# A change to a kernel

A Trainium2 kernel in raw Bass. Each change is traced through the code before it is run; then its result is given, and at the end why.

## The inputs

From the reference program:

~~~python
D_MODEL = 1024
BATCH = 1
SEQ = 256
DEPTH = 2
MLA_HEADS = 6
MLA_Q_RANK = 384
MLA_KV_RANK = 256
MLA_NOPE = 64
MLA_ROPE = 32
MLA_QK = MLA_NOPE + MLA_ROPE
MLA_V = 64
DIFF_HEADS = 4
DIFF_QK = 64
DIFF_V = 2 * DIFF_QK
GQA_HEADS = 6
GQA_KV_HEADS = 2
GQA_GROUP = GQA_HEADS // GQA_KV_HEADS
GQA_DIM = 64
GRID_W = 64
Q_BLOCK = 128
ROPE_THETA = 10000.0
EPS = 1e-6
FFN_HIDDEN = -(-(8 * D_MODEL) // (3 * 256)) * 256
IN_SIZES = [
    MLA_Q_RANK, MLA_KV_RANK, MLA_ROPE,
    DIFF_HEADS * 2 * DIFF_QK, DIFF_HEADS * 2 * DIFF_QK, DIFF_HEADS * DIFF_V,
    GQA_HEADS * GQA_DIM, GQA_KV_HEADS * GQA_DIM, GQA_KV_HEADS * GQA_DIM,
]
IN_WIDTH = sum(IN_SIZES)
IN_OFFSETS = [int(v) for v in np.cumsum(IN_SIZES)[:-1]]
MIX_WIDTH = MLA_HEADS * MLA_V + DIFF_HEADS * DIFF_V + GQA_HEADS * GQA_DIM
POOL_GROUPS = 4
POOL_WINDOWS = (2, 4, 8, 16)
POOL_WIDTH = 3 * D_MODEL // 8
POOL_GROUP_DIM = POOL_WIDTH // POOL_GROUPS
CONV_WIDTH = 3 * D_MODEL // 8
HEAD_DIM = 64
CONV_K = 3
def setup_inputs(seed=0):
    out = dict(first_inputs(seed))
    for name, value in second_inputs(seed + 1).items():
        if name != "x":
            out[name + "_2"] = value
    return out
def setup_inputs(seed=0):
    import zlib
    import numpy as np
    out = dict(_drawn_inputs(seed))
    spreads = {}
    factors = {'mla_q_norm': 8.0,
     'mla_kv_norm': 8.0,
     'mla_q_gain': 8.0,
     'mla_k_gain': 8.0,
     'diff_q_gain': 2.79,
     'diff_out_gain': 2.895,
     'gqa_q_gain': 8.0,
     'gqa_k_gain': 8.0,
     'norm_mix_pre_2': 3.499,
     'norm_mix_post_2': 5.174,
     'pool_scale_2': 4.071,
     'norm_mem_pre_2': 5.235,
     'norm_mem_post_2': 5.22,
     'norm_memkv_2': 3.581,
     'norm_ffn_pre_2': 3.696,
     'norm_ffn_post_2': 5.362}
    for name, (base, spread) in spreads.items():
        noise = np.random.default_rng([zlib.crc32(name.encode()), seed]).standard_normal(out[name].shape)
        drawn = base * np.exp(spread * noise) if base else spread * noise
        out[name] = __import__('jax').numpy.asarray(drawn.astype(out[name].dtype))
    for name, factor in factors.items():
        out[name] = (out[name] * factor).astype(out[name].dtype)
    return out
~~~

## The kernel

This version passes the check below. Parts that the changes do not touch are left out, as marked.

~~~python
import math
from contextlib import ExitStack
import numpy as np
import concourse.bass as bass
from concourse import mybir
F32 = mybir.dt.float32
F32R = mybir.dt.float32r
I32 = mybir.dt.int32
ALU = mybir.AluOpType
ACT = mybir.ActivationFunctionType
AX = mybir.AxisListType
P = 128
DM = 1024
T = 256
QT = T // P
DEPTH = 2
KD = DM // P
EPS = 1e-6
PAIR = 2 * T
MLA_H, MLA_QR, MLA_KVR, NOPE, ROPE, MLA_V = 6, 384, 256, 64, 32, 64
MLA_QK = NOPE + ROPE
DIF_H, DIF_D = 4, 64
# ... lines 23 to 42 left out
DH, DHD = 4, 64
AW = NG * DH * DHD
ROT = DHD // 4
MEM_H, MEM_D = 4, DM // 8
# ... lines 47 to 51 left out
CHUNK = 12 * P
RAW = 5
SPLIT = 4
BANKS = 3
# ... lines 56 to 107 left out
    at, n = {}, 0
    for k, a in cols.items():
        at[k] = (n, n + a.shape[1])
        n += a.shape[1]
    return at, np.ascontiguousarray(np.concatenate(list(cols.values()), 1))
class Stream:
    def __init__(self):
        self.blocks, self.used = [], []
    def add(self, source, row, rows, cols):
        width = sum(n for _, n in cols)
        if not self.used or self.used[-1] + width > CHUNK:
            self.used.append(0)
        place = (len(self.used) - 1, self.used[-1], rows, width)
        self.used[-1] += width
        self.blocks.append((source, row, cols, place))
        return place
# ... lines 124 to 128 left out
        for source, row, cols, (c, o, rows, width) in self.blocks:
# ... lines 130 to 135 left out
    def __init__(self, name, stream, source, operand, cols, rows, feature=True):
        self.name, self.operand, self.feature = name, operand, feature
        self.tiles = [[(k,) + stream.add(source, r, n, c) for k, (r, n) in enumerate(rows)] for c in cols]
def even(k, n=P):
    return [(i * n, n) for i in range(k)]
def first_jobs(stream):
    jobs = {}
    def job(name, *a, **k):
        jobs[name] = Job(name, stream, *a, **k)
    def cols(first, tiles, w=P):
# ... lines 146 to 175 left out
def second_jobs(stream):
    jobs = {}
    def job(name, *a, **k):
        jobs[name] = Job(name, stream, *a, **k)
    def cols(first, tiles, w=P):
# ... lines 181 to 232 left out
    at, n = {}, 0
    for name, c in gain_columns(block):
        at[name] = n
# ... lines 236 to 238 left out
    at, n = gain_places(block)
# ... lines 240 to 259 left out
class Signals:
    def __init__(self, ctx, nc, known, before=None, layers=1):
        self.ctx, self.nc, self.known, self.before, self.layers = ctx, nc, known or {}, before, layers
        self.sems = before.sems if before else {}
        self.marks, self.credit, self.last, self.writing = {}, {}, {}, None
    def sem(self, what):
        if what not in self.sems:
            self.sems[what] = self.ctx.enter_context(self.nc.semaphore(what))
        return self.sems[what]
    def mark(self, what, key=0):
        keys = self.marks.setdefault(what, [])
        assert key not in keys, (what, key)
        keys.append(key)
        self.last[self.writing] = what, key
        return self.sem(what), 1
    def own(self, layer):
        return self.at(layer, *self.last[self.writing])
    def previous(self, layer, what):
        return self.sem(what), layer * len(self.known.get(what, "?")) + self.start(what)
    def start(self, what):
        n = self.credit.get(what, 0)
        if self.before:
            n += self.before.start(what) + self.before.layers * len(self.before.known.get(what, ()))
        return n
# ... lines 284 to 289 stand in the diff
        return self.sem(what), layer * total + (last + 1 - total) + self.start(what)
def transformer(nc, known, stream_a, jobs_a, stream_b, jobs_b, const_at,
                x_in, mem_in, pos_in, w_a, w_b, gains_a, gains_b, consts, out):
# ... lines 293 to 299 stand in the diff
        end = (nc.sbuf_usable_end - base) // 4
        cursor = [0]
        def place(name, cols, dt=F32, at=None):
            cols = (cols,) if isinstance(cols, int) else cols
            n = math.prod(cols)
            if at is None:
# ... lines 306 to 319 left out
        whi = [place(f"weights_hi{i}", CHUNK, F32R) for i in range(SPLIT)]
        wlo = [place(f"weights_lo{i}", CHUNK, F32R) for i in range(SPLIT)]
        X = place("x", (KD, T))
        Y = place("y", (KD, T))
# ... lines 324 to 326 left out
        ROOT = place("root", PAIR)
        RSTD = place("rstd", PAIR)
        T1 = place("t1", PAIR)
        T2 = place("t2", PAIR)
        ROW = place("row", 64)
# ... lines 332 to 342 left out
        ident, ones, blocks = const("ident"), const("ones"), const("blocks")
# ... lines 344 to 351 left out
        QK = a1.place("qk", (24, T))
        DV = a1.place("dif_v", (QT, DIF_H * DIF_V))
        GV = a1.place("gqa_v", (QT, GQA_KV * GQA_D))
# ... lines 355 to 375 left out
        VB = b1.place("v_b", (QT, AW))
# ... lines 377 to 382 left out
        PB = b1.place("probs_b", (NG, QT, P))
# ... lines 384 to 386 left out
        PIN = place("pool_in", (NP_, PAD + T), F32, yat)
# ... lines 388 to 403 left out
        MK = b2.place("mem_k", (MEM_H, T))
        MVB = b2.place("mem_v", (QT, MW))
        MQ = b2.place("mem_q", (MEM_H, T))
# ... lines 407 to 415 left out
        bank = [ctx.enter_context(nc.psum_tensor(f"bank{i}", [P, PAIR], F32)) for i in range(BANKS)]
        score_bank = [ctx.enter_context(nc.psum_tensor(f"scores{i}", [P, PAIR], F32)) for i in range(2)]
# ... lines 418 to 422 left out
        arrived = {0: [ctx.enter_context(nc.semaphore(f"a_arrived{i}")) for i in range(RAW)],
                   1: [ctx.enter_context(nc.semaphore(f"b_arrived{i}")) for i in range(RAW)]}
# ... lines 425 to 429 left out
        class Plan:
# ... lines 431 to 435 left out
            def bank(self, name):
                return bank[self.uses[name] % BANKS]
            def last_chunk(self, name):
                return self.jobs[name].tiles[-1][-1][1]
        def split_hi(pl, act, l, upto):
            s = pl.s
            while pl.hi_next < min(upto + 1, pl.stream.chunks):
# ... lines 443 to 445 left out
                if c < SPLIT:
                    act.wait_ge(*s.last_user(l, "split_free", c, SPLIT))
                else:
                    act.wait_ge(*s.at(l, "split_free", c - SPLIT))
                nc.scalar.activation(whi[c % SPLIT][:, 0:n], raw[c % RAW][:, 0:n], ACT.Copy).then_inc(*s.mark("weights_hi", c))
                pl.hi_next += 1
        def split_lo(pl, dve, l, upto):
            s = pl.s
            while pl.lo_next < min(upto + 1, pl.stream.chunks):
# ... lines 455 to 457 left out
                nc.vector.tensor_tensor(wlo[c % SPLIT][:, 0:n], raw[c % RAW][:, 0:n],
                                        whi[c % SPLIT][:, 0:n].bitcast(F32), ALU.subtract).then_inc(*s.mark("raw_free", c))
                pl.lo_next += 1
        def start_use(pl, pe, l, name):
            n = pl.uses[name]
            assert n == pl.next_use, (name, n, pl.next_use)
            pl.next_use += 1
            if n >= BANKS:
                pe.wait_ge(*pl.s.at(l, *pl.freed[n - BANKS]))
            return bank[n % BANKS]
        def free_split(pl, ins):
# ... lines 469 to 474 stand in the diff
            hi, lo, ready = pl.operands[job.operand]
            first = True
            for t, tile in enumerate(job.tiles):
                for k, (slot, c, o, rows, width) in enumerate(tile):
                    if c != pl.chunk_at:
                        pe.wait_ge(*s.at(l, "raw_free", c))
                        pl.chunk_at = c
                    if (job.operand, slot) not in pl.ready:
                        pe.wait_ge(*s.at(l, *ready(slot)))
# ... lines 484 to 486 left out
                    if job.feature:
                        dst = ps[0:width, t * T:(t + 1) * T]
# ... lines 489 to 493 left out
                    else:
                        for m in range(QT):
                            dst = ps[:, m * width:(m + 1) * width]
# ... lines 497 to 502 left out
                    if o + width == pl.stream.used[c]:
                        pl.unfreed = c
                        if tile is not job.tiles[-1] or not last_k:
                            free_split(pl, ins)
            ins.then_inc(*s.mark("filled", name))
        def load_root_table(tag):
            n = 52 + ("n1", "n2", "n3", "mem", "p1", "p2", "p3", "latent").index(tag)
            nc.scalar.activation(ROW[:, n:n + 1], eps_col, ACT.Sqrt)
        def scalar_norm(pl, act, l, tag, src, ready):
            s = pl.s
# ... lines 513 to 519 stand in the diff
            nc.scalar.activation(ROOT[:, 0:T], pl.bank(f"{tag}_sum")[:, 0:T], ACT.Sqrt, scale=1.0 / DM, bias=eps_col)\
              .then_inc(*s.mark("norm_root", tag))
        def squares_of(tag):
            return MSQ if tag == "mem" else SQ
        def tensor_norm(pl, pe, l, tag):
            s = pl.s
            branch = {"p1": "out", "p2": "mo", "p3": "down"}.get(tag)
            ps = start_use(pl, pe, l, f"{tag}_sum")
            for k in range(KD):
# ... lines 529 to 533 left out
                ins = nc.tensor.matmul(ps[:, 0:T], ones, squares_of(tag)[:, k, :], start=(k == 0), stop=(k == KD - 1))
            ins.then_inc(*s.mark("filled", f"{tag}_sum"))
        def vector_rstd(pl, dve, l, tag, n=T):
            s = pl.s
            dve.wait_ge(*s.own(l))
            dve.wait_ge(*s.at(l, "norm_root", tag))
            nc.vector.reciprocal(RSTD[:, 0:n], ROOT[:, 0:n]).then_inc(*s.mark("norm_rstd", tag))
            dve.wait_ge(*s.at(l, "norm_rstd", tag))
# ... lines 542 to 555 stand in the diff
            for k in range(KD):
                act.wait_ge(*s.at(l, "norm_n", (tag, k)))
                nc.scalar.activation(hi[:, k, :], src[:, k, :], ACT.Copy).then_inc(*s.mark("norm_hi", (tag, k)))
        eps_col = ROW[:, 63:64]
        class Heads:
# ... lines 561 to 589 left out
        def tensor_values(pl, pe, l, h, u):
            s, un = pl.s, h.units[u]
            pe.wait_ge(*s.at(l, "head_probs_t", u))
            o, rows = un["out"]
# ... lines 594 to 606 left out
        def vector_weights(pl, dve, l, h, n):
# ... lines 608 to 618 left out
            else:
# ... lines 620 to 622 left out
                for m in range(QT):
                    ins = nc.vector.scalar_tensor_tensor(out=pr[:, m, :], in0=pr[:, m, :], scalar=ROW[:, r + 4 + m:r + 5 + m],
# ... lines 625 to 649 left out
        NLAM = ROW[:, 32:33]
        ga, _ = gain_places(0)
        def gain_a(name, k=0):
            return LA[:, ga[name] + k:ga[name] + k + 1]
# ... lines 654 to 657 left out
        order_a = [("norm", "n1")]
        for j in plain:
            order_a.append(("job", j))
        order_a += [("job", "dq0"), ("job", "dq1"), ("latent", 0), ("turn", "dq0"), ("job", "dk0"), ("turn", "dq1"),
                    ("job", "dk1"), ("turn", "dk0"), ("job", "g0"), ("turn", "dk1"), ("job", "g1"), ("turn", "g0"),
                    ("job", "dv0"), ("turn", "g1"), ("job", "dv1"), ("job", "gv")]
        late = [f"uq{i}" for i in range(3)] + [f"uk{i}" for i in range(3)] + ["uv0", "uv1"]
        prev = None
        for j in late:
            order_a.append(("job", j))
# ... lines 668 to 674 stand in the diff
            order_a += [("job", f"gate{i}"), ("job", f"up{i}")]
        order_a += [("job", f"down{i}") for i in range(4)]
        def free_a(name):
            if name in ("cq0", "cq1", "ckv"):
                return ("latent_sq", name)
# ... lines 680 to 692 left out
        uses_a = []
        for kind, name in order_a:
            if kind == "norm":
                uses_a.append((f"{name}_sum", ("norm_root", name)))
            elif kind == "job":
                uses_a.append((name, free_a(name)))
            elif kind == "latent":
# ... lines 700 to 708 stand in the diff
            "ckv": (MH[:, 3:5, :], ML[:, 3:5, :], lambda k: ("latent_lo", 3 + k)),
            "mix": (MH, ML, lambda k: ("dif_lo", k // 2) if k < DIF_H else ("mix_lo", k)),
            "h": (HH, HL, lambda k: ("hidden_lo", k))})
        def dif_head(h):
            return {"qk": [(QK[c * 64:(c + 1) * 64, h, :], QK[c * 64:(c + 1) * 64, 4 + h, :]) for c in range(2)],
                    "v": lambda kt: DV[:, kt, h * DIF_V:(h + 1) * DIF_V], "out": (h, slice(0, P)),
                    "ready": [("values", "dv1"), ("qk_rope", "dk1")]}
# ... lines 716 to 721 left out
        def mla_head(h):
            half = h % 2
            return {"qk": [(QK[0:MLA_QK, 12 + h, :], QK[0:MLA_QK, 18 + h, :])],
                    "v": lambda kt: MV[:, kt, h * MLA_V:(h + 1) * MLA_V],
                    "out": (7 + h // 2, slice(half * 64, half * 64 + 64)), "first": half == 0,
                    "ready": [("values", "uv1"), ("qk_rope", "uk2")]}
        KS = a1.place("gqa_keys", (2, T))
        heads_a = Heads("a", [dif_head(h) for h in range(4)] + [gqa_head(h) for h in range(6)] + [mla_head(h) for h in range(6)],
                        PA, PTA, turn_bank[0], mix_bank, lambda o: ("dif_sq", o) if o < DIF_H else ("mix_lo", o))
        def rope_scale(name):
            return {"dq": DIF_D ** -0.5, "uq": MLA_QK ** -0.5}.get(name[:2], GQA_D ** -0.5 if name[0] == "g" else 1.0)
        def tensor_a(pe, l):
            A.writing = "tensor"
# ... lines 735 to 746 stand in the diff
                    ps = start_use(pl, pe, l, "latent_sum")
                    for a, b in ((0, 3), (3, 5)):
                        for k in range(a, b):
                            pe.wait_ge(*s.at(l, "latent_sq", ("cq0", "cq0", "cq1", "ckv", "ckv")[k]))
                            ins = nc.tensor.matmul(ps[:, (a // 3) * T:(a // 3 + 1) * T], ones, Y[:, k, :], start=(k == a), stop=(k == b - 1))
                    ins.then_inc(*s.mark("filled", "latent_sum"))
                elif kind == "turn":
                    _, at, fam, rows = next(q for q in qk_jobs if q[0] == name)
# ... lines 755 to 759 left out
                    nc.tensor.matmul(ps[0:rows, :], lhs[0:rows, 0:rows], sq_of(at)[0:rows, :],
                                     start=True, stop=True).then_inc(*s.mark("filled", f"{name}_sum"))
                    ps = start_use(pl, pe, l, f"{name}_turn")
                    nc.tensor.matmul(ps[0:rows, :], const_a("turn_" + fam)[0:rows, 0:rows],
                                     QK[0:rows, at:at + 2, :].rearrange("p a n -> p (a n)"),
                                     start=True, stop=True).then_inc(*s.mark("filled", f"{name}_turn"))
                elif kind == "attention":
# ... lines 767 to 771 left out
                    for i in range(n):
# ... lines 773 to 780 left out
                        if i == 13:
                            for j in range(2):
                                ps = start_use(pl, pe, l, f"dif_sum{j}")
                                pe.wait_ge(*s.at(l, "dif_sq", 2 * j + 1))
                                nc.tensor.matmul(ps[:, :], ones, SQ[:, 2 * j:2 * j + 2, :].rearrange("p a n -> p (a n)"),
                                                 start=True, stop=True).then_inc(*s.mark("filled", f"dif_sum{j}"))
                    tensor_values(pl, pe, l, h, pend)
            free_split(pl, pe.drain())
# ... lines 789 to 792 left out
        def out_a_hi(pl, act, l, u):
            s, h = pl.s, heads_a
            o, rows = h.units[u]["out"]
            ps = h.outs[o % 2]
            if u < 4:
                act.wait_ge(*s.at(l, "head_heads", u))
                nc.scalar.activation(Y[:, u, :], ps[:, 0:T], ACT.Copy, scale=DOUT).then_inc(*s.mark("dif_raw", u))
                nc.scalar.activation(SQ[:, u, :], ps[:, 0:T], ACT.Square).then_inc(*s.mark("dif_sq", u))
            elif u % 2 == 1:
                act.wait_ge(*s.at(l, "head_heads", u))
                if o == 4:
                    act.wait_ge(*s.at(l, "filled", "uv1"))
                nc.scalar.activation(MH[:, o, :], ps[:, 0:T], ACT.Copy).then_inc(*s.mark("mix_hi", o))
        def out_a_lo(pl, dve, l, u):
# ... lines 807 to 809 left out
            if u >= DIF_H and u % 2 == 1:
                dve.wait_ge(*s.at(l, "mix_hi", o))
                nc.vector.tensor_tensor(ML[:, o, :], ps[:, 0:T], MH[:, o, :].bitcast(F32), ALU.subtract)\
                  .then_inc(*s.mark("mix_lo", o))
        DOUT = ROW[:, 34:35]
        def scalar_a(act, l):
            A.writing = "scalar"
            pl, s = plan_a, A
            pl.hi_next = 0
# ... lines 819 to 832 stand in the diff
                    if name in ("cq0", "cq1", "ckv"):
                        a, b = {"cq0": (0, 2), "cq1": (2, 3), "ckv": (3, 5)}[name]
                        src = ps[:, 0:(b - a) * T].rearrange("p (a n) -> p a n", n=T)
                        act.wait_ge(*s.at(l, "filled", name))
                        if name == "cq0":
                            act.wait_ge(*s.at(l, "norm_lo", ("n1", KD - 1)))
                        nc.scalar.activation(CC[:, a:b, :], src, ACT.Copy).then_inc(*s.mark("latent_raw", name))
                        nc.scalar.activation(Y[:, a:b, :], src, ACT.Square).then_inc(*s.mark("latent_sq", name))
                    elif name == "kr":
                        act.wait_ge(*s.at(l, "filled", name))
                        src = ps[NOPE:MLA_QK, 0:T].rearrange("p (a n) -> p a n", a=1)
                        nc.scalar.activation(QK[NOPE:MLA_QK, 18:24, :], src.to_broadcast([ROPE, 6, T]), ACT.Copy,
                                             scale=gain_a("mla_k_gain")[NOPE:MLA_QK, :]).then_inc(*s.mark("kr_raw"))
                        nc.scalar.activation(KRQ[NOPE:MLA_QK, :, :], src.to_broadcast([ROPE, 2, T]), ACT.Square).then_inc(*s.mark("kr_sq"))
                    elif name in [q[0] for q in qk_jobs]:
                        _, at, fam, rows = next(q for q in qk_jobs if q[0] == name)
                        act.wait_ge(*s.at(l, "filled", name))
                        i = [q[0] for q in qk_jobs].index(name)
                        if i >= 2:
                            act.wait_ge(*s.at(l, "filled", f"{qk_jobs[i - 2][0]}_sum"))
# ... lines 853 to 858 left out
                        for t, g in parts:
                            dst = QK[0:rr, at:at + 2, :] if t is None else QK[0:rr, at + t, :]
                            src = two(ps[0:rr, :]) if t is None else ps[0:rr, t * T:(t + 1) * T]
# ... lines 862 to 867 left out
                    elif name.startswith("gate"):
                        act.wait_ge(*s.at(l, "filled", name))
# ... lines 870 to 886 left out
                elif kind == "turn":
                    _, at, fam, rows = next(q for q in qk_jobs if q[0] == name)
# ... lines 889 to 894 left out
                elif kind == "attention":
# ... lines 896 to 899 left out
                    for i in range(n):
# ... lines 901 to 906 left out
                        if i == 13:
                            for j in range(2):
                                act.wait_ge(*s.at(l, "filled", f"dif_sum{j}"))
# ... lines 910 to 913 left out
                            for j in range(2):
                                act.wait_ge(*s.at(l, "dif_n", j))
                                act.wait_ge(*s.at(l, "filled", "uv1"))
                                nc.scalar.activation(MH[:, 2 * j:2 * j + 2, :], Y[:, 2 * j:2 * j + 2, :], ACT.Copy).then_inc(*s.mark("dif_hi", j))
# ... lines 918 to 923 left out
        def vector_a(dve, l):
            A.writing = "vector"
            pl, s = plan_a, A
            pl.lo_next = 0
            dve.wait_ge(*s.previous(l, "x_new"))
            nc.vector.tensor_copy(LA[:, :], GA[:, bass.ds(l, 1), :].rearrange("p a n -> p (a n)")).then_inc(*s.mark("gains"))
            dve.wait_ge(*s.at(l, "gains"))
# ... lines 931 to 940 stand in the diff
                    vector_norm_out(pl, dve, l, name, X, lambda k, g="attn_norm" if name == "n1" else "ffn_norm": gain_a(g, k), XL, XH)
                elif kind == "job":
                    split_lo(pl, dve, l, pl.last_chunk(name) + 2)
                    ps = pl.bank(name)
                    if name in ("dv0", "dv1", "gv", "uv0", "uv1"):
                        dst = {"dv0": DV[:, :, 0:T], "dv1": DV[:, :, T:2 * T], "gv": GV[:, :, :],
                               "uv0": MV[:, :, 0:T], "uv1": MV[:, :, T:MLA_H * MLA_V]}[name]
                        w = {"gv": P, "uv1": P}.get(name, T)
                        dve.wait_ge(*s.at(l, "filled", name))
                        nc.vector.tensor_copy(dst, ps[:, 0:2 * w].rearrange("p (m n) -> p m n", m=2)).then_inc(*s.mark("values", name))
                    elif name[0] == "o" or name.startswith("down"):
                        i = int(name[-1])
                        dve.wait_ge(*s.at(l, "filled", name))
                        nc.vector.tensor_tensor(X[:, 2 * i:2 * i + 2, :], X[:, 2 * i:2 * i + 2, :], two(ps[:, :]), ALU.add)\
                          .then_inc(*s.mark("x_new", name))
                    elif name.startswith("up"):
                        i = int(name[2:])
                        dve.wait_ge(*s.at(l, "tanh", i))
                        nc.vector.scalar_tensor_tensor(out=hid(i), in0=two(TG[:, :]), scalar=1.0, in1=two(pl.bank(f"gate{i}")[:, :]),
                                                       op0=ALU.add, op1=ALU.mult).then_inc(*s.mark("gated", f"gate{i}"))
                        dve.wait_ge(*s.at(l, "filled", name))
                        dve.wait_ge(*s.at(l, "gated", f"gate{i}"))
                        nc.vector.scalar_tensor_tensor(out=hid(i), in0=two(ps[:, :]), scalar=0.5, in1=hid(i),
                                                       op0=ALU.mult, op1=ALU.mult).then_inc(*s.mark("hidden", i))
# ... lines 965 to 968 left out
                elif kind == "latent":
                    vector_rstd(pl, dve, l, "latent", PAIR)
                    for k in range(5):
                        g = gain_a("mla_q_norm", k) if k < 3 else gain_a("mla_kv_norm", k - 3)
                        r = RSTD[:, 0:T] if k < 3 else RSTD[:, T:PAIR]
                        dve.wait_ge(*s.at(l, "latent_raw", ("cq0", "cq0", "cq1", "ckv", "ckv")[k]))
# ... lines 975 to 980 left out
                elif kind == "turn":
                    _, at, fam, rows = next(q for q in qk_jobs if q[0] == name)
# ... lines 983 to 1096 left out
        for kind, name in order_b:
# ... lines 1098 to 1142 left out
        def tensor_dil_values(pe, l, i):
# ... lines 1144 to 1151 left out
            rows = slice((h % 2) * DHD, (h % 2 + 1) * DHD)
# ... lines 1153 to 1159 left out
        def vector_dil(dve, l, i):
# ... lines 1161 to 1167 left out
            for g0, gn in ((0, 2), (2, 1)):
                src = score_bank[g0 // 2][:, 0:gn * kts * P].rearrange("p (g n) -> p g n", g=gn)
                dst = PB[:, g0:g0 + gn, 0:kts, :].rearrange("p g k n -> p g (k n)")
                mk = mask[:, g0:g0 + gn, QT - kts:QT, :].rearrange("p g k n -> p g (k n)")
                ins = nc.vector.scalar_tensor_tensor(out=dst, in0=src, scalar=DHD ** -0.5, in1=mk, op0=ALU.mult, op1=ALU.add)
# ... lines 1173 to 1176 left out
        def scalar_dil_exp(act, l, i):
# ... lines 1178 to 1181 left out
            nc.scalar.activation(p, p, ACT.Exp, bias=ROW[:, 0:1], accum_out=ROW[:, 1:2]).then_inc(*s.mark("dil_exp", i))
        def vector_dil_weights(dve, l, i):
# ... lines 1184 to 1186 left out
            nc.vector.reciprocal(ROW[:, 2:3], ROW[:, 1:2]).then_inc(*s.mark("dil_recip", i))
            dve.wait_ge(*s.at(l, "dil_recip", i))
            p = PB[:, :, 0:kts, :].rearrange("p g k n -> p g (k n)")
            nc.vector.tensor_scalar(p, p, ROW[:, 2:3], None, ALU.mult).then_inc(*s.mark("dil_weights", i))
# ... lines 1191 to 1197 left out
                c = min(4, n - 4 * b)
                ins = nc.scalar.activation(PTB[:, 4 * b:4 * b + c, :], turn_bank[b][:, 0:c * P].rearrange("p (c n) -> p c n", n=P), ACT.Copy)
            ins.then_inc(*s.mark("dil_probs_t", i))
        def dil_phase(i):
            return (i if i < 8 else None, i - 1 if 1 <= i < 9 else None, i - 2 if 2 <= i < 10 else None)
# ... lines 1203 to 1208 stand in the diff
            pl.next_use, pl.chunk_at, pl.ready, pl.unfreed = 0, None, set(), None
# ... lines 1210 to 1215 stand in the diff
                    at = qk_at(name)
                    pe.wait_ge(*s.at(l, "qk_raw", name))
                    ps = start_use(pl, pe, l, f"{name}_turn")
                    nc.tensor.matmul(ps[:, :], const_b("turn_dil"), QKB[:, at:at + 2, :].rearrange("p a n -> p (a n)"),
                                     start=True, stop=True).then_inc(*s.mark("filled", f"{name}_turn"))
# ... lines 1221 to 1239 left out
            free_split(pl, pe.drain())
        def scalar_y(pl, act, l, name, sq_tag):
            s = pl.s
            i = int(name[-1])
            act.wait_ge(*s.at(l, "filled", name))
            ps = two(pl.bank(name)[:, :])
            nc.scalar.activation(Y[:, 2 * i:2 * i + 2, :], ps, ACT.Copy).then_inc(*s.mark("y_raw", name))
# ... lines 1247 to 1252 left out
        def vector_memo(dve, l, u):
            s = B
            dve.wait_ge(*s.at(l, "memo_hi", u))
            nc.vector.tensor_tensor(OML[:, u, :], mix_bank[u % 2][:, 0:T], OMH[:, u, :].bitcast(F32), ALU.subtract)\
              .then_inc(*s.mark("memo_lo", u))
        def scalar_b(act, l):
            B.writing = "scalar"
            pl, s = plan_b, B
            pl.hi_next = 0
# ... lines 1262 to 1269 stand in the diff
                    elif name == "n2":
                        scalar_norm(pl, act, l, name, X, lambda k: ("x_new", ("p1", k // 2)))
                    else:
                        scalar_norm(pl, act, l, name, X, lambda k: ("x_new", ("p2", k // 2)))
                    scalar_norm_out(pl, act, l, name, MNH if name == "mem" else XH)
                elif kind == "post":
                    scalar_norm(pl, act, l, name, Y, None)
                elif kind == "job":
                    split_hi(pl, act, l, pl.last_chunk(name) + 2)
                    ps = pl.bank(name)
                    if name in QK_B:
                        at = qk_at(name)
                        act.wait_ge(*s.at(l, "filled", name))
                        nc.scalar.activation(QKB[:, at:at + 2, :], two(ps[:, :]), ACT.Copy).then_inc(*s.mark("qk_raw", name))
                    elif name in ("a0", "a1"):
                        g = 2 * int(name[1])
                        act.wait_ge(*s.at(l, "filled", name))
# ... lines 1287 to 1289 left out
                    elif name in ("bx01", "bxb2", "bb01"):
                        act.wait_ge(*s.at(l, "filled", name))
# ... lines 1292 to 1298 left out
                    elif name.startswith("pool"):
                        j = int(name[4:])
                        act.wait_ge(*s.at(l, "filled", name))
                        act.wait_ge(*s.at(l, "filled", "pool1"))
# ... lines 1303 to 1322 left out
                    elif name.startswith("mk") or name.startswith("mq"):
                        i = int(name[2])
                        act.wait_ge(*s.at(l, "filled", name))
                        dst, sc = (MK, 1.0) if name[1] == "k" else (MQ, MEM_D ** -0.5)
# ... lines 1327 to 1381 left out
        def vector_b(dve, l):
# ... lines 1383 to 1386 left out
            nc.vector.tensor_copy(LB[:, :], GB[:, bass.ds(l, 1), :].rearrange("p a n -> p (a n)")).then_inc(*s.mark("gains"))
            dve.wait_ge(*s.at(l, "gains"))
            for kind, name in order_b:
# ... lines 1390 to 1400 left out
                elif kind == "job":
                    split_lo(pl, dve, l, pl.last_chunk(name) + 2)
                    ps = pl.bank(name)
                    if free_b(name)[0] == "values":
                        i = int(name[-1])
                        dst = VB if name[0] == "v" else MVB
# ... lines 1407 to 1427 left out
                    elif free_b(name)[0] == "branch":
# ... lines 1429 to 1434 left out
                        dst = T_of(i) if b == 0 else two(ROOT[:, :])
# ... lines 1436 to 1447 left out
                    elif name.startswith("ua"):
                        i = int(name[2:])
                        dve.wait_ge(*s.at(l, "tap2", i))
                        for back in (1, 2):
                            for t in range(2):
                                c = CV2[:, t * T + back:(t + 1) * T]
                                ins = nc.vector.scalar_tensor_tensor(out=c, in0=ps[:, t * T:(t + 1) * T - back],
# ... lines 1455 to 1522 left out
        def vector_pool(dve, l):
            s = B
            dve.wait_ge(*s.at(l, "pool_in", "a1"))
            src, w = PIN, 1
            bufs = [PW, PW2]
            for n in range(NP_):
                dst = bufs[n % 2]
# ... lines 1530 to 1532 left out
                src, w = dst, 2 * w
# ... lines 1534 to 1554 left out
        def _(sp):
# ... lines 1556 to 1560 left out
            for b, s, stream, src in ((0, A, stream_a, w_a), (1, B, stream_b, w_b)):
# ... lines 1562 to 1566 left out
                with sp.Fori(0, DEPTH) as l:
                    for c in range(stream.chunks):
# ... lines 1569 to 1573 left out
                        sp.dma_start(raw[c % RAW][:, 0:n], src[bass.ds(l, 1), c, :, 0:n].rearrange("a p n -> (a p) n"))\
                          .then_inc(arrived[b][c % RAW], 16)
            sp.wait_ge(*B.at(DEPTH - 1, "x_new", ("p3", 3)))
            sp.dma_start(out, X[:, :, :]).then_inc(loaded["out"], 16)
            sp.wait_ge(loaded["out"], 16)
        def vector_angles(dve):
# ... lines 1580 to 1583 left out
            nc.vector.tensor_scalar(ANG[:, :], ANG[:, :], const_b("inv_freq"), None, ALU.mult).then_inc(*O.mark("angle", 1))
            dve.wait_ge(*O.at(0, "angle", 1))
            near = 1.5 * 2.0 ** 23
            nc.vector.tensor_scalar(TURNS[:, :], ANG[:, :], 1.0 / (2.0 * PI), None, ALU.mult).then_inc(*O.mark("turns", 0))
            dve.wait_ge(*O.at(0, "turns", 0))
            nc.vector.tensor_scalar(TURNS[:, :], TURNS[:, :], near, None, ALU.add).then_inc(*O.mark("turns", 1))
            dve.wait_ge(*O.at(0, "turns", 1))
            nc.vector.tensor_scalar(TURNS[:, :], TURNS[:, :], -near, None, ALU.add).then_inc(*O.mark("turns", 2))
# ... lines 1592 to 1604 left out
            nc.vector.tensor_scalar(TURNS[:, :], ANG[:, :], -1.0, None, ALU.mult).then_inc(*O.mark("abs", 0))
            dve.wait_ge(*O.at(0, "abs", 0))
            nc.vector.tensor_tensor(TURNS[:, :], TURNS[:, :], ANG[:, :], ALU.max).then_inc(*O.mark("abs", 1))
            dve.wait_ge(*O.at(0, "abs", 1))
            nc.vector.tensor_scalar(TURNS[:, :], TURNS[:, :], -1.0, PI / 2.0, ALU.mult, ALU.add).then_inc(*O.mark("from_top"))
        @block.vector
        def _(dve):
            nc.vector.memset(eps_col, EPS).then_inc(*O.mark("eps"))
            dve.sem_inc(A.sem("raw_free"), RAW)
            dve.sem_inc(A.sem("x_new"), 1)
            for n in ("x", "gains_a", "gains_b", "const", "const_a"):
                dve.wait_ge(loaded[n], 16)
            with dve.Fori(0, DEPTH) as l:
                vector_a(dve, l)
            vector_angles(dve)
            dve.wait_ge(*O.at(0, "sines"))
            with dve.Fori(0, DEPTH) as l:
                vector_b(dve, l)
# ... lines 1623 to 1636 left out
        def _(pe):
            for n in ("const", "const_a"):
                pe.wait_ge(loaded[n], 16)
            pe.sem_inc(A.sem("split_free"), SPLIT)
# ... lines 1641 to 1646 left out
def kernel(**inputs):
# ... lines 1648 to 1661 left out
    known = None
    for _ in range(2):
        nc = _bacc.Bacc("TRN2", target_bir_lowering=False, num_devices=1)
        args = [nc.dram_tensor(f"in_{n}", v.shape, mybir.dt.from_np(v.dtype), kind="ExternalInput").ap() for n, v in arrays.items()]
        args.append(nc.dram_tensor("out", (P, KD, T), F32, kind="ExternalOutput").ap())
        known = transformer(nc, known, stream_a, jobs_a, stream_b, jobs_b, const_at, *args)
# ... lines 1668 to 1670 left out
~~~

## The check

Each version is built for the chip and then run in the instruction-level simulator with its race detector on. The run must end, and the outputs must be finite and agree with the reference within bounds. A version can fail by a data race, a semaphore race, a deadlock, NaN or inf, wrong values, a read of memory that it has not written, or a refusal by the build. The simulator fills memory that was never written with NaN and refuses most reads of bytes that still belong to an earlier tile.

## Change 1, to the kernel above

~~~diff
--- before.py
+++ after.py
@@ -284,6 +284,9 @@
     def at(self, layer, what, key=0):
         keys = self.known.get(what, [key])
         return self.sem(what), layer * len(keys) + keys.index(key) + 1 + self.start(what)
+    def a_layer_before(self, layer, what, key=0):
+        keys = self.known.get(what, [key])
+        return self.sem(what), (layer - 1) * len(keys) + keys.index(key) + 1 + self.start(what)
     def last_user(self, layer, what, n, ring):
         total = len(self.known.get(what, range(64)))
         last = max(c for c in range(total) if c % ring == n)
@@ -293,7 +296,7 @@
     ctx = ExitStack()
     with ctx:
         A = Signals(ctx, nc, known and known[0], layers=DEPTH)
-        A.credit = {"raw_free": RAW, "split_free": SPLIT, "x_new": 1}
+        A.credit = {"raw_free": RAW, "split_free": SPLIT, "x_new": 2 * KD // 2}
         B = Signals(ctx, nc, known and known[1], before=A, layers=DEPTH)
         O = Signals(ctx, nc, known and known[2])
         base = -(-nc.sbuf_base // 32) * 32
@@ -469,6 +472,36 @@
             if pl.unfreed is not None:
                 ins.then_inc(*pl.s.mark("split_free", pl.unfreed))
                 pl.unfreed = None
+        def first_products(pl, pe, l, name, hi_ready):
+            s, job = pl.s, pl.jobs[name]
+            ps = start_use(pl, pe, l, name)
+            hi, lo, ready = pl.operands[job.operand]
+            steps = [(t, k) + job.tiles[t][k][1:] for t in range(len(job.tiles)) for k in range(KD)]
+            for low in (False, True):
+                for n, (t, k, c, o, rows, width) in enumerate(steps):
+                    dst = ps[0:width, t * T:(t + 1) * T]
+                    if not low:
+                        if c != pl.chunk_at:
+                            pe.wait_ge(*s.at(l, "raw_free", c))
+                            pl.chunk_at = c
+                        if t == 0:
+                            pe.wait_ge(*s.at(l, *hi_ready(k)))
+                        ins = nc.tensor.matmul(dst, wlo[c % SPLIT][0:rows, o:o + width], hi[0:rows, k, :], start=(n == 0), stop=False,
+                                               skip_group_check=True)
+                        free_split(pl, ins)
+                        nc.tensor.matmul(dst, whi[c % SPLIT][0:rows, o:o + width], hi[0:rows, k, :], start=False, stop=False,
+                                         skip_group_check=True)
+                    else:
+                        if t == 0:
+                            pe.wait_ge(*s.at(l, *ready(k)))
+                            pl.ready.add((job.operand, k))
+                        ins = nc.tensor.matmul(dst, whi[c % SPLIT][0:rows, o:o + width], lo[0:rows, k, :], start=False, stop=(k == KD - 1),
+                                               skip_group_check=True)
+                        if n < len(steps) - 1:
+                            free_split(pl, ins)
+                        if o + width == pl.stream.used[c]:
+                            pl.unfreed = c
+            ins.then_inc(*s.mark("filled", name))
         def products(pl, pe, l, name):
             s, job = pl.s, pl.jobs[name]
             ps = start_use(pl, pe, l, name)
@@ -513,7 +546,9 @@
             load_root_table(tag)
             for k in range(0, KD, 2):
                 if ready:
-                    if ready(k):
+                    if tag == "n1":
+                        act.wait_ge(*s.a_layer_before(l, *ready(k)))
+                    elif ready(k):
                         act.wait_ge(*s.at(l, *ready(k)))
                     nc.scalar.activation(squares_of(tag)[:, k:k + 2, :], src[:, k:k + 2, :], ACT.Square).then_inc(*s.mark("norm_sq", (tag, k // 2)))
             act.wait_ge(*s.at(l, "filled", f"{tag}_sum"))
@@ -542,14 +577,13 @@
         def vector_norm_out(pl, dve, l, tag, src, gains, lo, hi):
             s = pl.s
             vector_rstd(pl, dve, l, tag)
-            for k in range(KD + 1):
-                if k < KD:
-                    nc.vector.scalar_tensor_tensor(out=Y[:, k, :], in0=src[:, k, :], scalar=gains(k), in1=RSTD[:, 0:T],
-                                                   op0=ALU.mult, op1=ALU.mult).then_inc(*s.mark("norm_n", (tag, k)))
-                if k >= 1:
-                    dve.wait_ge(*s.at(l, "norm_hi", (tag, k - 1)))
-                    nc.vector.tensor_tensor(lo[:, k - 1, :], Y[:, k - 1, :], hi[:, k - 1, :].bitcast(F32),
-                                            ALU.subtract).then_inc(*s.mark("norm_lo", (tag, k - 1)))
+            for k in range(KD):
+                nc.vector.scalar_tensor_tensor(out=Y[:, k, :], in0=src[:, k, :], scalar=gains(k), in1=RSTD[:, 0:T],
+                                               op0=ALU.mult, op1=ALU.mult).then_inc(*s.mark("norm_n", (tag, k)))
+            for k in range(KD):
+                dve.wait_ge(*s.at(l, "norm_hi", (tag, k)))
+                nc.vector.tensor_tensor(lo[:, k, :], Y[:, k, :], hi[:, k, :].bitcast(F32),
+                                        ALU.subtract).then_inc(*s.mark("norm_lo", (tag, k)))
         def scalar_norm_out(pl, act, l, tag, hi):
             s = pl.s
             src = MR if tag == "mem" else Y
@@ -668,7 +702,7 @@
             if prev and not prev.startswith("uv"):
                 order_a.append(("turn", prev))
             prev = j
-        order_a += [("attention", 0)]
+        order_a += [("lambda", 0), ("attention", 0)]
         order_a += [("job", f"o{i}") for i in range(4)]
         order_a += [("norm", "n2")]
         for i in range(KF // 2):
@@ -700,9 +734,10 @@
                 uses_a.append(("latent_sum", ("norm_root", "latent")))
             elif kind == "turn":
                 uses_a += [(f"{name}_sum", ("qk_root", name)), (f"{name}_turn", ("qk_t2", name))]
+            elif kind == "lambda":
+                uses_a.append(("lam_sum", ("lam_exp", 0)))
             elif kind == "attention":
                 uses_a += [("dif_sum0", ("dif_root", 0)), ("dif_sum1", ("dif_root", 1))]
-        uses_a.insert(0, ("lam_sum", ("lam_exp",)))
         plan_a = Plan(0, A, stream_a, jobs_a, uses_a, {
             "x": (XH, XL, lambda k: ("norm_lo", ("n1", k))), "x2": (XH, XL, lambda k: ("norm_lo", ("n2", k))),
             "cq": (MH, ML, lambda k: ("latent_lo", k)),
@@ -735,12 +770,15 @@
             pl = plan_a
             s = A
             pl.next_use, pl.chunk_at, pl.ready, pl.unfreed = 0, None, set(), None
-            ps = start_use(pl, pe, l, "lam_sum")
-            pe.wait_ge(*s.at(l, "lam_prod"))
-            nc.tensor.matmul(ps[:, 0:2], ones[0:DIF_D, :], ROW[0:DIF_D, 40:42], start=True, stop=True).then_inc(*s.mark("filled", "lam_sum"))
             for kind, name in order_a:
                 if kind == "norm":
                     tensor_norm(pl, pe, l, name)
+                elif kind == "lambda":
+                    ps = start_use(pl, pe, l, "lam_sum")
+                    pe.wait_ge(*s.at(l, "lam_prod"))
+                    nc.tensor.matmul(ps[:, 0:2], ones[0:DIF_D, :], ROW[0:DIF_D, 40:42], start=True, stop=True).then_inc(*s.mark("filled", "lam_sum"))
+                elif kind == "job" and name in ("cq0", "gate0"):
+                    first_products(pl, pe, l, name, lambda k: ("norm_hi", ("n1" if name == "cq0" else "n2", k)))
                 elif kind == "job":
                     products(pl, pe, l, name)
                 elif kind == "latent":
@@ -819,14 +857,15 @@
             for kind, name in order_a:
                 if kind == "norm":
                     if name == "n1":
-                        act.wait_ge(*s.at(l, "filled", "lam_sum"))
-                        nc.scalar.activation(ROW[:, 42:44], pl.bank("lam_sum")[:, 0:2], ACT.Exp).then_inc(*s.mark("lam_exp"))
-                        scalar_norm(pl, act, l, name, X, lambda k: ("gains",))
                         split_hi(pl, act, l, 1)
+                        scalar_norm(pl, act, l, name, X, lambda k: ("x_new", f"down{k // 2}"))
                     else:
                         scalar_norm(pl, act, l, name, X, lambda k: ("x_new", f"o{k // 2}"))
                     scalar_norm_out(pl, act, l, name, XH)
                     continue
+                if kind == "lambda":
+                    act.wait_ge(*s.at(l, "filled", "lam_sum"))
+                    nc.scalar.activation(ROW[:, 42:44], pl.bank("lam_sum")[:, 0:2], ACT.Exp).then_inc(*s.mark("lam_exp"))
                 if kind == "job":
                     split_hi(pl, act, l, pl.last_chunk(name) + 2)
                     ps = pl.bank(name)
@@ -931,10 +970,11 @@
             nc.vector.tensor_tensor(ROW[:, 40:42], LA[:, ga["diff_lq1"]:ga["diff_lq1"] + 2], LA[:, ga["diff_lk1"]:ga["diff_lk1"] + 2],
                                     ALU.mult).then_inc(*s.mark("lam_prod"))
             nc.vector.tensor_tensor(DOUT, gain_a("diff_out_gain"), gain_a("lambda_rest"), ALU.mult).then_inc(*s.mark("dout"))
-            dve.wait_ge(*s.at(l, "lam_exp"))
-            nc.vector.scalar_tensor_tensor(out=NLAM, in0=ROW[:, 43:44], scalar=gain_a("lambda_init"), in1=ROW[:, 42:43],
-                                           op0=ALU.subtract, op1=ALU.subtract).then_inc(*s.mark("nlam"))
             for kind, name in order_a:
+                if kind == "lambda":
+                    dve.wait_ge(*s.at(l, "lam_exp"))
+                    nc.vector.scalar_tensor_tensor(out=NLAM, in0=ROW[:, 43:44], scalar=gain_a("lambda_init"), in1=ROW[:, 42:43],
+                                                   op0=ALU.subtract, op1=ALU.subtract).then_inc(*s.mark("nlam"))
                 if kind == "norm":
                     if name == "n1":
                         split_lo(pl, dve, l, 1)
@@ -1203,6 +1243,7 @@
         heads_m = Heads("m", [{"qk": [(MQ[:, h, :], MK[:, h, :])], "v": (lambda kt, h=h: MVB[:, kt, h * MEM_D:(h + 1) * MEM_D]),
                                "out": (h, slice(0, P)), "ready": [("values", "mv1"), ("mem_qk", f"mq{h // 2}")]} for h in range(MEM_H)],
                         PM, PTM, turn_bank[0], mix_bank, lambda o: ("memo_lo", o))
+        first_of_b = {"q0": "n1", "mk0": "mem", "mq0": "n2", "ua0": "n3"}
         def tensor_b(pe, l):
             B.writing = "tensor"
             pl, s = plan_b, B
@@ -1210,6 +1251,8 @@
             for kind, name in order_b:
                 if kind in ("norm", "post"):
                     tensor_norm(pl, pe, l, name)
+                elif kind == "job" and name in first_of_b:
+                    first_products(pl, pe, l, name, lambda k: ("norm_hi", (first_of_b[name], k)))
                 elif kind == "job":
                     products(pl, pe, l, name)
                 elif kind == "turn":
@@ -1262,8 +1305,8 @@
             for kind, name in order_b:
                 if kind == "norm":
                     if name == "n1":
-                        scalar_norm(pl, act, l, name, X, lambda k: ("gains",))
                         split_hi(pl, act, l, 1)
+                        scalar_norm(pl, act, l, name, X, lambda k: ("x_new", ("p3", k // 2)))
                     elif name == "mem":
                         act.wait_ge(loaded["mem"], l * 16 + 16)
                         scalar_norm(pl, act, l, name, MR, lambda k: None)
~~~

### Trace

**Step 1. Hunks in order.**
- `a_layer_before` is new: target `(layer - 1) * len(keys) + index + 1 + start`.
- `A.credit["x_new"]` goes from 1 to `2 * KD // 2`.
- `first_products` is new: two passes over one PSUM bank, touching `whi`, `wlo`, `hi`, `lo`, `raw_free`, `split_free`, `filled`.
- `scalar_norm` for `n1` waits through `a_layer_before`.
- `vector_norm_out` becomes two loops over `Y`, `hi`, `lo`.
- `order_a` gains `("lambda", 0)` before attention, and `lam_sum` leaves use 0.
- The PE and Act lambda code and DVE's `NLAM` code move from the layer head to that entry, and `cq0` and `gate0` take `first_products`.
- `scalar_a` and `scalar_b` call `split_hi(…, 1)` before the `n1` norm and wait on `x_new` instead of `gains`.
- `tensor_b` uses `first_products` for `q0`, `mk0`, `mq0`, `ua0`.

**Step 2. The credit.** `KD = 1024 // 128 = 8`, so `2 * KD // 2` is 8. The marks on `x_new` in `vector_a` are `o0..o3` and `down0..down3`, so `len(keys)` is 8 and one layer raises the semaphore by 8. The new credit equals a whole layer before layer 0, which fits `a_layer_before`. The question is who adds those 8. `start(what)` only enters wait targets; it emits no instruction. The emitted increment is in the vector block:

`dve.sem_inc(A.sem("raw_free"), RAW)`
`dve.sem_inc(A.sem("x_new"), 1)`

Neither line is in the diff. The other credits match their increments: `raw_free` has RAW = 5 and `sem_inc(…, RAW)`, `split_free` has SPLIT = 4 and `pe.sem_inc(…, SPLIT)`. The old `x_new` matched too, 1 and 1. Now the books say 8 and the hardware value is 1. Lines 1623 to 1636 are left out, but the old value balanced at 1, and no hunk adds an increment of `x_new` anywhere.

**Step 3. First trip, layer 0, on DVE.** `vector_a` opens with `dve.wait_ge(*s.previous(l, "x_new"))`. `previous` gives `layer * 8 + start`, which is `0 * 8 + 8 = 8`. The semaphore holds 1. Every marked increment of `x_new` in A comes from DVE, inside `vector_a`, after this wait: `.then_inc(*s.mark("x_new", name))` in the job branch. The B marks come in `vector_b`, after A's loop on the same queue. The wait for 8 has no instruction left that can raise the value, so DVE stops before copying `LA`.

**Step 4. The other engines in layer 0.** Act runs `split_hi` for chunks 0 and 1, which needs arrived weights and `split_free` credit from PE; both can come. Then the norm: k = 0 waits `down0` (index 4): `(0 - 1) * 8 + 4 + 1 + 8 = 5`. The value is 1, so Act stops at its first square. PE waits `norm_sq` of `n1`, which Act never gives. Sync loads five raw chunks and then needs `raw_free` from `split_lo`, which DVE never reaches. All four queues stand still. In a middle layer the targets would be 8 higher and are never reached.

**Step 5. Could a race come first?** At layer 0 Act no longer waits on `gains`, which stood behind the DVE waits on `loaded["x"]`. The new wait on `x_new` rests on an increment issued before those load waits. However, target 5 is not met by 1, so the read of `X` does not occur. Whether the scalar block waits on `x` itself is left out, and it does not matter here.

**Step 6. `first_products` on PSUM.** `cq0` has two tiles, eight k steps each; `dst` is columns 0:256 and 256:512 of one 2 KiB bank. `start` is set only at n = 0. The Trainium skill's PSUM page says that a first matmul clears the written bits of the whole bank over the quadrants written, so tile 1's first matmul at n = 8 overwrites and the rest add. That holds for width 128. Operands are SBUF and the output is PSUM, so they are legal.

**Step 7. Weight ring.** Two tiles take 2048 columns, chunks 0 and 1 of 1536. The high pass waits `raw_free` at each new chunk, which the low pass reuses. Chunk 0 is set as unfreed only in the low pass, so `whi` is still held. For `gate0`, the preceding `o3` splits to its last chunk + 2, and 2048 columns reach no further. The low pass waits `norm_lo`, which depends only on `norm_hi`, and no cycle arises.

**Step 8. Bank reuse across layers.** With `lam_sum` gone from use 0, `n1_sum` takes bank 0 with no wait in `start_use`. Its first matmul follows the square after `down0` alone. Taking `plain` as the four names cq0, cq1, ckv, kr (its line is left out), there are 81 uses, so bank 0 last held use 78, `down1`. `down3` needs 22 × 2 × 128 = 5632 columns, which pass the two chunks split ahead, so PE waited for a `raw_free` issued by DVE after `x_new` of `down2`. DVE is a strict FIFO, so that reader is past; the margin is thin but holds under that count.

**Step 9. Lambda and norm loops.** `uses_a` gets `lam_sum` before the two `dif_sum` uses, the order in which PE calls `start_use`; `("lam_exp", 0)` matches the default key. `lam_prod` precedes its PE read, and `nlam` waits on `lam_exp`. The wait before `NLAM` is used in `vector_weights` lies in left-out lines. In `vector_norm_out` each subtraction still waits `norm_hi`, which follows the write of `Y[:, k, :]`.

**Step 10. Forecast.** The reused bank and the moved lambda are lesser doubts. The credit mismatch is met on every schedule, at the first DVE wait of layer 0: target 8, value 1, with every raise behind the wait itself. The run is expected to hang.

Verdict before the run: it deadlocks (chance of passing: 3 in 100).

### Result

The version deadlocked.

~~~text
DeadlockException: Deadlock detected!
simulate(): machine quiescent with 14 timeline(s) still parked — deadlock:
  Core 0: DVE waits for an instruction of its own.
  The program has branches, so an instruction said to be still to come may never run.
  Core 0: DVE is stuck at I-14910 (FusedRegOps, just before kernel.py:968): x_new (Sem120) is 1 and must be >= 8. DVE I-2245 (TensorTensor, kernel.py:994) would add 1, but comes 331 instructions after this wait, on the same engine; 19 more instructions would add to it.
  Core 0: PE is stuck at I-6443 (Matmult, kernel.py:569): norm_sq (Sem210) is 0 and must be >= 1. ACT I-4062 (Activation, kernel.py:553) would add 1, but ACT is stuck at it; 23 more instructions would add to it.
  Core 0: PL is stuck at I-14733 (EventSemaphore): barrier_Pool_Activation_PE_DVE_SP_gather (Sem96) is 0 and must be >= 4. SP I-14730 (Drain, just after kernel.py:1620) would add 1, but comes 511 instructions after I-14741, where SP is stuck; 3 more instructions would add to it.
  Core 0: SP is stuck at I-14741 (FusedRegOps, just before kernel.py:1617): raw_free (Sem119) is 5 and must be >= 6. DVE I-1581 (TensorTensor, kernel.py:461) would add 1, but comes 6 instructions after I-14910, where DVE is stuck; 171 more instructions would add to it.
~~~

## Trying a fix

Steps 2 and 3 found this fault: DVE holds `x_new` at 1 and needs 8, with `A.credit` at 8 beside `sem_inc` of 1. The repair raises the increment to 8 and, for step 5's doubt, issues it after the load waits.

~~~diff
--- before.py
+++ after.py
@@ -1655,7 +1655,7 @@
             nc.vector.memset(eps_col, EPS).then_inc(*O.mark("eps"))
             dve.sem_inc(A.sem("raw_free"), RAW)
-            dve.sem_inc(A.sem("x_new"), 1)
             for n in ("x", "gains_a", "gains_b", "const", "const_a"):
                 dve.wait_ge(loaded[n], 16)
+            dve.sem_inc(A.sem("x_new"), 2 * KD // 2)
             with dve.Fori(0, DEPTH) as l:
                 vector_a(dve, l)
~~~

DVE's first wait for 8 is met, and Act's targets 5 to 8 open only after `x` has landed. In B the first `p3` targets are 21 to 24, exactly A's last four increments. The risk lies in what the hang hid: Act now squares after `down0` alone, so bank 0 rests on the thin `raw_free` order, and the placement of `SQ` is left out. Both seem likely to hold. Chance of passing: 80 in 100.

The patched version passed the check.

The pass confirms that an increment of 8 releases DVE's first wait and that the later targets are met. The patch cures the fault and keeps the whole change. Issuing the increment after all five loads delays Act's first square in layer 0 as the old `gains` wait did; whether that order is needed depends on left-out lines. The patched version was not run on a chip.

## Why change 1 failed

The deciding rule comes from the code: `start(what)` puts a credit into wait targets only, so an instruction has to emit an increment of the same size. Before the change both numbers were 1, which kept the wait at the head of `vector_a` satisfiable. The Trainium skill's page on debugging hangs names unsatisfiable semaphore waits as a usual cause, so a chip would likely hang too (not run).

The trace in hindsight. The forecast was right, by the right cause: steps 2 and 3 decided it, and step 4's Act target of 5 recounts correctly.

Step 4 is false in "In a middle layer the targets would be 8 higher": `DEPTH = 2`, so there is no middle layer, only a second and last one.

Step 5's doubt, an increment issued before the load waits, remained as a doubt once the value matched the credit; the left-out scalar block may wait on `x` itself. The patched version removes it by issuing the increment after those waits.

Step 8 assumed the left-out `plain`, and step 7 partly rests on unseen job layouts. The patched version's pass answers the doubts of steps 6 to 9 for the simulator only.

To carry over. When a change alters a semaphore credit that only shifts wait targets, find the instruction that emits that credit and check that both numbers agree, starting with the first wait of layer 0; then check what that instruction is ordered after.
